# A change to a kernel

A Trainium2 kernel in Tile for eight cores. Each change is traced through the code before it is run; then its result is given, and at the end why.

## The inputs

From the reference program:

~~~python
D_MODEL = 1024
BATCH = 1
SEQ = 2048
DEPTH = 1
GDN_HEADS = 8
GDN_HEAD_DIM = 128
GDN_WIDTH = GDN_HEADS * GDN_HEAD_DIM
GDN_CONV = 4
CHUNK = 64
CONV_WIDTH = 1024
SHORT_CONV = 3
MIX_WIDTH = GDN_WIDTH + CONV_WIDTH
EPS = 1e-6
PROJ_SPLITS = (
    3 * GDN_WIDTH,
    GDN_WIDTH,
    GDN_HEADS,
    GDN_HEADS,
    CONV_WIDTH,
    CONV_WIDTH,
    CONV_WIDTH,
    CONV_WIDTH,
)
PROJ_WIDTH = sum(PROJ_SPLITS)
kernel_name = "hybrid_gdn_shortconv_block"
_drawn_inputs = setup_float32
def setup_float32(seed: int = 0) -> dict:
    key = jax.random.key(0)
    ks = jax.random.split(key, 12)
    f32 = jnp.float32
    x = jax.random.normal(ks[0], (BATCH, SEQ, D_MODEL), f32)
    norm_in_w = 1.0 + 0.02 * jax.random.normal(ks[1], (DEPTH, D_MODEL), f32)
    w_in = jax.random.normal(ks[2], (DEPTH, D_MODEL, PROJ_WIDTH), f32) * D_MODEL ** -0.5
    conv_qkv_w = jax.random.normal(ks[3], (DEPTH, GDN_CONV, 3 * GDN_WIDTH), f32) * GDN_CONV ** -0.5
    A_log = jnp.log(jax.random.uniform(ks[4], (DEPTH, GDN_HEADS), f32, minval=1.0, maxval=16.0))
    dt = jnp.exp(jax.random.uniform(ks[5], (DEPTH, GDN_HEADS), f32,
                                    minval=math.log(1e-3), maxval=math.log(1e-1)))
    dt_bias = dt + jnp.log(-jnp.expm1(-dt))
    gdn_norm_w = 1.0 + 0.02 * jax.random.normal(ks[6], (DEPTH, GDN_HEAD_DIM), f32)
    conv_w = jax.random.normal(ks[7], (DEPTH, SHORT_CONV, CONV_WIDTH), f32) * SHORT_CONV ** -0.5
    conv_b = 0.01 * jax.random.normal(ks[8], (DEPTH, CONV_WIDTH), f32)
    w_out = jax.random.normal(ks[9], (DEPTH, MIX_WIDTH, D_MODEL), f32) * MIX_WIDTH ** -0.5
    final_norm_w = 1.0 + 0.02 * jax.random.normal(ks[10], (D_MODEL,), f32)
    return {"x": x, "norm_in_w": norm_in_w, "w_in": w_in, "conv_qkv_w": conv_qkv_w,
            "A_log": A_log, "dt_bias": dt_bias, "gdn_norm_w": gdn_norm_w,
            "conv_w": conv_w, "conv_b": conv_b, "w_out": w_out,
            "final_norm_w": final_norm_w}
def setup_float32(seed=0):
    import zlib
    import numpy as np
    out = dict(_drawn_inputs(seed))
    spreads = {}
    factors = {'norm_in_w': 2.811, 'gdn_norm_w': 7.763, 'conv_b': 8.0, 'final_norm_w': 2.923}
    for name, (base, spread) in spreads.items():
        noise = np.random.default_rng([zlib.crc32(name.encode()), seed]).standard_normal(out[name].shape)
        drawn = base * np.exp(spread * noise) if base else spread * noise
        out[name] = jnp.asarray(drawn.astype(out[name].dtype))
    for name, factor in factors.items():
        out[name] = (out[name] * factor).astype(out[name].dtype)
    return out
def setup_inputs():
    return {k: jnp.asarray(v).astype(jnp.bfloat16) for k, v in setup_float32(0).items()}
~~~

## The kernel

This version passes the check below. Parts that the changes do not touch are left out, as marked.

~~~python
from concourse import mybir
import concourse.bass as bass
BF = mybir.dt.bfloat16
F32 = mybir.dt.float32
I32 = mybir.dt.int32
AF = mybir.ActivationFunctionType
OP = mybir.AluOpType
GROUPS = [list(range(8))]
EPS = 1e-6
def input_shard_spec():
    return {}
def bc(ap, axis, n):
    u = ap.unsqueeze(axis)
    shp = list(u.shape)
    shp[axis] = n
    return u.to_broadcast(shp)
def kernel(tc, ins, outs):
    nc = tc.nc
    out = outs[0]
    x = ins["x"][0]
    w_in = ins["w_in"][0].rearrange("(k p) c -> p k c", p=128)
    w_out = ins["w_out"][0].rearrange("(k p) c -> p k c", p=128)
    cq = ins["conv_qkv_w"][0]
    cw = ins["conv_w"][0]
    pid = nc.sync.partition_id()
    from contextlib import ExitStack
    with ExitStack() as es:
        cst = es.enter_context(tc.sbuf_pool(name="cst", bufs=1))
        big = es.enter_context(tc.sbuf_pool(name="big", bufs=4))
        wk = es.enter_context(tc.sbuf_pool(name="wk", bufs=2))
# ... lines 31 to 38 stand in the diff
        nc.vector.memset(prn[:], 0.0)
        nc.scalar.dma_start(out=prn[0:8, :], in_=ins["norm_in_w"][0].rearrange("(k p) -> k p", p=128))
        nc.scalar.dma_start(out=prn[8:9, :], in_=ins["gdn_norm_w"][:, :])
        wab = cst.tile([128, 8, 16], BF, name="wab")
        nc.scalar.dma_start(out=wab[:], in_=w_in[:, :, 4096:4112])
        dtb = cst.tile([128, 8], BF, name="dtb")
# ... lines 45 to 51 stand in the diff
        COLS = [0, 1024, 2048, 3072, 6160, 5136, 4112, 7184]
        W = [cst.tile([128, 8, 128], BF, name=f"w{i}") for i in range(8)]
        def loadw(i):
            return nc.sync.dma_start(out=W[i][:], in_=w_in[:, :, bass.ds(pid * 128 + COLS[i], 128)])
        loadw(1)
        loadw(0)
        ji = cst.tile([128, 128], I32, name="ji")
        ii = cst.tile([128, 128], I32, name="ii")
        nc.gpsimd.iota(ji[:], [[0, 128]], base=0, channel_multiplier=1)
        nc.gpsimd.iota(ii[:], [[1, 128]], base=0, channel_multiplier=0)
        xi = cst.tile([128, 128], I32, name="xi")
        nc.vector.tensor_tensor(out=xi[:], in0=ji[:], in1=ii[:], op=OP.bitwise_xor)
        pairi = cst.tile([128, 128], I32, name="pairi")
        identf = cst.tile([128, 128], F32, name="identf")
        nc.vector.tensor_tensor(out=identf[:], in0=ji[:], in1=ii[:], op=OP.is_equal)
        ident = cst.tile([128, 128], BF, name="ident")
        nc.vector.tensor_copy(out=ident[:], in_=identf[:])
        uincl = cst.tile([128, 128], F32, name="uincl")
        nc.vector.tensor_tensor(out=uincl[:], in0=ji[:], in1=ii[:], op=OP.is_le)
        lstr = cst.tile([128, 128], F32, name="lstr")
        nc.vector.tensor_tensor(out=lstr[:], in0=ji[:], in1=ii[:], op=OP.is_gt)
        uinb = cst.tile([128, 128], BF, name="uinb")
        nc.vector.tensor_copy(out=uinb[:], in_=uincl[:])
        ustr = cst.tile([128, 128], F32, name="ustr")
        nc.vector.tensor_tensor(out=ustr[:], in0=ji[:], in1=ii[:], op=OP.is_lt)
        xu = cst.tile([128, 128], F32, name="xu")
        nc.vector.tensor_tensor(out=xu[:], in0=xi[:], in1=ustr[:], op=OP.mult)
        onef = cst.tile([128, 128], F32, name="onef")
        nc.vector.memset(onef[:], 1.0)
        oneb = cst.tile([128, 1], BF, name="oneb")
        nc.vector.memset(oneb[:], 1.0)
        nh = cst.tile([128, 8], F32, name="nh")
        nc.vector.memset(nh[:], -0.5)
        epst = cst.tile([128, 1], F32, name="epst")
        nc.vector.memset(epst[:], EPS)
        pair = cst.tile([128, 128], F32, name="pair")
        nc.vector.tensor_single_scalar(out=pairi[:], in_=xi[:], scalar=63, op=OP.bitwise_and)
        nc.vector.tensor_scalar(out=pair[:], in0=pairi[:], scalar1=0.0, scalar2=None, op0=OP.is_equal)
        gl = []
        for l in range(8):
            t = cst.tile([128, 128], BF, name=f"gge{l}")
            nc.vector.tensor_scalar(out=t[:], in0=xu[:], scalar1=float(2 ** l), scalar2=None, op0=OP.is_ge)
            gl.append(t)
        msk = []
        for l in range(7):
            t = cst.tile([128, 128], BF, name=f"msk{l}")
            nc.vector.tensor_tensor(out=t[:], in0=gl[l][:], in1=gl[l + 1][:], op=OP.subtract)
            msk.append(t)
        E = []
        for l in range(1, 7):
            t = cst.tile([128, 4, 128], BF, name=f"E{l}")
            nc.gpsimd.tensor_copy(out=t[:], in_=bc(ident[:], 1, 4))
            E.append(t)
        pn = ps.tile([128, 32], BF, tag="g", name="pn")
        nc.tensor.transpose(pn[:], prn[:], ident[0:32, 0:32])
        nw = cst.tile([128, 16], F32, name="nw")
        nc.vector.tensor_copy(out=nw[:], in_=pn[:, 0:16])
        gnw = nw[:, 8:9]
        pp = ps.tile([128, 32], BF, tag="g", name="pp")
        nc.tensor.transpose(pp[:], prm[:], ident[0:32, 0:32])
        par_t = cst.tile([128, 32], F32, name="par_t")
        nc.vector.tensor_copy(out=par_t[:], in_=pp[:])
        def cqw(b, j):
            return par_t[:, 8 + j * 3 + b:9 + j * 3 + b]
        def cww(j):
            return par_t[:, 20 + j:21 + j]
# ... lines 118 to 230 stand in the diff
        prevC = [None]
        Sb_prev = [None]
        st = [dict() for _ in range(4)]
        def genA(sb):
            d = st[sb]
            kq = d["kq"] = wk.tile([128, 4, 2, 128], BF, name="kq")
            kT = d["kT"] = wk.tile([128, 4, 128], BF, name="kT")
            vT = d["vT"] = wk.tile([128, 4, 128], BF, name="vT", bufs=1)
            dst = [kq[:, :, 1, :], kT[:], vT[:]]
            for b in (1, 0, 2):
                r = []
                yield from proj(b, sb, r)
                P = wk.tile([128, 515], BF, name=f"P{b}")
                if sb == 0:
                    nc.gpsimd.memset(P[:, 0:3], 0.0)
                else:
                    nc.gpsimd.tensor_copy(out=P[:, 0:3], in_=prevP[b][:, 512:515])
                prevP[b] = P
                nc.scalar.activation(out=P[:, 3:515], in_=r[0][:], func=AF.Copy)
                t = [wk.tile([128, 512], BF, name=f"t{j}") for j in range(4)]
                for j in range(4):
                    nc.vector.tensor_scalar(out=t[j][:], in0=P[:, j:j + 512], scalar1=cqw(b, j), scalar2=None, op0=OP.mult)
                    if j % 2 == 1:
                        yield
                nc.vector.tensor_tensor(out=t[0][:], in0=t[0][:], in1=t[1][:], op=OP.add)
# ... lines 256 to 270 stand in the diff
            return t.rearrange("p n (m e b) -> p n m e b", e=2, b=b)[:, :, :, odd, :]
        def genB(sb):
            d = st[sb]
            kq, kT, vT = d["kq"], d["kT"], d["vT"]
            cs = slice(sb * 4, sb * 4 + 4)
            qT = kq[:, :, 1, :]
            k2 = wk.tile([128, 4, 128], BF, tag="sq", name="k2")
            q2 = wk.tile([128, 4, 128], BF, tag="sq", name="q2")
            nc.scalar.activation(out=k2[:], in_=kT[:], func=AF.Square)
            nc.gpsimd.tensor_tensor(out=q2[:], in0=qT, in1=qT, op=OP.mult)
            qd = wk.tile([128, 4, 128], BF, name="qd")
            nc.gpsimd.tensor_tensor(out=qd[:], in0=qT, in1=EGB[:, cs, :], op=OP.mult)
            yield
            pss = ps.tile([128, 8], F32, tag="g", name="pss")
            for n in range(4):
                mm(pss[:, n:n + 1], k2[:, n, :], oneb[:])
                mm(pss[:, 4 + n:5 + n], q2[:, n, :], oneb[:])
            sq = wk.tile([128, 4], F32, name="sqq")
            nc.vector.tensor_scalar(out=sq[:], in0=pss[:, 4:8], scalar1=EPS, scalar2=128.0 * 128.0 * EPS, op0=OP.add, op1=OP.mult)
            sk = wk.tile([128, 4], F32, name="sk")
            nc.vector.tensor_scalar(out=sk[:], in0=pss[:, 0:4], scalar1=EPS, scalar2=None, op0=OP.add)
            rk = wk.tile([128, 4], F32, name="rk")
            nc.gpsimd.tensor_tensor(out=rk[:], in0=sk[:], in1=nh[:, 0:4], op=OP.pow)
            vk = wk.tile([128, 4, 2, 128], BF, name="vk")
            UAK = wk.tile([128, 4, 3, 128], BF, name="UAK")
            yield
            rc = wk.tile([128, 4], F32, name="rc")
            nc.vector.reciprocal(out=rc[:], in_=sk[:])
            cn = wk.tile([128, 4], F32, name="cn")
            cnb = wk.tile([128, 4], BF, name="cnb")
            ce = wk.tile([128, 4], F32, name="ce")
            cv = wk.tile([128, 4], F32, name="cv")
            nc.vector.scalar_tensor_tensor(out=cnb[:], in0=rc[:], scalar=-1.0, in1=beta[:, cs], op0=OP.mult, op1=OP.mult)
            pcb = ps.tile([128, 4, 128], F32, tag="g", name="pcb")
            for n in range(4):
                mm(pcb[:, n, :], cnb[:, n:n + 1].to_broadcast([128, 128]), ident[:])
            nc.vector.scalar_tensor_tensor(out=cn[:], in0=rc[:], scalar=-1.0, in1=beta[:, cs], op0=OP.mult, op1=OP.mult)
            nc.vector.tensor_tensor(out=ce[:], in0=cn[:], in1=eg3[:, 0, cs], op=OP.mult)
            yield
            nc.vector.tensor_tensor(out=kq[:, :, 0, :], in0=pcb[:], in1=kT[:], op=OP.mult)
            nc.vector.tensor_tensor(out=cv[:], in0=rk[:], in1=beta[:, cs], op=OP.mult)
            yield
            for n2 in range(2):
                pkk = ps.tile([128, 2, 2, 128], F32, tag="g", name="pkk")
                for m in range(2):
                    n = n2 * 2 + m
                    mm(pkk[:, m], kT[:, n, :], kq[:, n])
                nc.vector.tensor_tensor(out=UAK[:, n2 * 2:n2 * 2 + 2, 0:2, :], in0=pkk[:], in1=bc(DT[:, sb * 4 + n2 * 2:sb * 4 + n2 * 2 + 2, :], 2, 2), op=OP.mult)
                yield
            Um = [wk.tile([128, 4, 128], BF, name=f"Um{l}", bufs=1) for l in range(7)]
            R = wk.tile([128, 4, 128], BF, name="R")
            T = wk.tile([128, 4, 128], BF, name="T")
            nc.vector.tensor_tensor(out=Um[0][:], in0=UAK[:, :, 0, :], in1=bc(msk[0][:], 1, 4), op=OP.mult)
            nc.vector.tensor_tensor(out=R[:], in0=Um[0][:], in1=bc(ident[:], 1, 4), op=OP.add)
            for l in range(1, 7):
                nc.gpsimd.tensor_tensor(out=Um[l][:], in0=UAK[:, :, 0, :], in1=bc(msk[l][:], 1, 4), op=OP.mult)
            yield
            nc.vector.transpose(out=T[:].rearrange("p a b -> p (a b)"), in_=R[:].rearrange("p a b -> p (a b)"))
            ptk = ps.tile([128, 2, 4, 128], BF, tag="g", name="ptk")
            for n in range(4):
                nc.tensor.transpose(ptk[:, 0, n, :], kT[:, n, :], ident[:])
                nc.tensor.transpose(ptk[:, 1, n, :], vT[:, n, :], ident[:])
            yield
            for n in range(4):
                nc.scalar.activation(out=UAK[:, n, 2, :], in_=ptk[:, 0, n, :], func=AF.Copy, scale=eg3[:, 1, sb * 4 + n:sb * 4 + n + 1])
                nc.scalar.activation(out=vk[:, n, 1, :], in_=ptk[:, 0, n, :], func=AF.Copy, scale=ce[:, n:n + 1])
                nc.scalar.activation(out=vk[:, n, 0, :], in_=ptk[:, 1, n, :], func=AF.Copy, scale=cv[:, n:n + 1])
                if n % 2 == 1:
                    yield
            for l in range(1, 7):
# ... lines 341 to 343 left out
                pe_ = ps.tile([128, 4, nb, b], F32, tag="lev", bufs=1, name="pe_")
                for n in range(4):
                    mm(pe_[:, n], Um[l][:, n, :], par(T[:], l, 0)[:, n])
                idb = bc(ident[:].rearrange("p (m e b) -> p m e b", e=2, b=b)[:, :, 0, :], 1, 4)
                nc.vector.tensor_tensor(out=par(Et[:], l, 0), in0=pe_[:], in1=idb, op=OP.add)
                yield
                ptr = ps.tile([128, 2, 4, nb, b], F32, tag="levtr", bufs=1, name="ptr")
                for n in range(4):
                    if l < 6:
                        mm(ptr[:, 1, n], R[:, n, :], par(Et[:], l, 0)[:, n])
                for n in range(4):
                    mm(ptr[:, 0, n], Et[:, n, :], par(R[:], l, 1)[:, n])
                if l < 6:
                    nc.scalar.activation(out=par(T[:], l, 0).rearrange("p n m b -> p (n m) b"), in_=ptr[:, 1].rearrange("p n m b -> p (n m) b"), func=AF.Copy)
                nc.scalar.activation(out=par(R[:], l, 1).rearrange("p n m b -> p (n m) b"), in_=ptr[:, 0].rearrange("p n m b -> p (n m) b"), func=AF.Copy)
                yield
            uw = wk.tile([128, 4, 2, 128], BF, name="uw")
            for n2 in range(2):
                puw = ps.tile([128, 2, 2, 128], F32, tag="g", name="puw")
                for m in range(2):
                    n = n2 * 2 + m
                    mm(puw[:, m], R[:, n, :], vk[:, n])
                nc.scalar.activation(out=uw[:, n2 * 2:n2 * 2 + 2], in_=puw[:], func=AF.Copy)
                yield
            QP = wk.tile([128, 4, 128], BF, name="QP")
            MT = wk.tile([128, 4, 128], BF, name="MT")
            for n2 in range(2):
                pqm = ps.tile([128, 2, 2, 128], F32, tag="g", name="pqm")
                s2 = slice(n2 * 2, n2 * 2 + 2)
                for m in range(2):
                    n = n2 * 2 + m
                    mm(pqm[:, m], uw[:, n, 1, :], UAK[:, n, 1:3, :])
                nc.vector.tensor_tensor(out=QP[:, s2, :], in0=pqm[:, :, 0, :], in1=qd[:, s2, :], op=OP.add)
                nc.scalar.activation(out=MT[:, s2, :], in_=pqm[:, :, 1, :], func=AF.Copy)
                yield
            d.update(sq=sq, UAK=UAK, uw=uw, QP=QP, MT=MT)
        def genC(sb):
            d = st[sb]
            UAK, uw, QP, MT = d["UAK"], d["uw"], d["QP"], d["MT"]
            po = ps.tile([128, 4, 128], F32, tag="o", bufs=1, name="po")
            for n in range(4):
                c = sb * 4 + n
                Sb = Sb_prev[0]
                if c < 15:
                    pS = ps.tile([128, 128], F32, tag="S", bufs=1, name="pS")
                    mm(pS[:], UAK[:, n, 2, :], uw[:, n, 0, :], start=True, stop=(c == 0))
                    Sn = wk.tile([128, 128], BF, name="Sn")
                    if c == 0:
                        nc.vector.tensor_copy(out=Sn[:], in_=pS[:])
                        nc.vector.tensor_copy(out=Sf[:], in_=pS[:])
                    else:
                        mm(pS[:], MT[:, n, :], Sb[:], start=False, stop=True)
                        nc.vector.scalar_tensor_tensor(out=Sn[:], in0=Sf[:], scalar=eg3[:, 2, c:c + 1], in1=pS[:], op0=OP.mult, op1=OP.add)
                        nc.vector.scalar_tensor_tensor(out=Sf[:], in0=Sf[:], scalar=eg3[:, 2, c:c + 1], in1=pS[:], op0=OP.mult, op1=OP.add)
                    Sb_prev[0] = Sn
                mm(po[:, n, :], uw[:, n, 0, :], UAK[:, n, 1, :], start=True, stop=(c == 0))
                if c > 0:
                    mm(po[:, n, :], Sb[:], QP[:, n, :], start=False, stop=True)
                yield
            sz = d["sz"]
            o2 = wk.tile([128, 4, 128], BF, tag="sq", name="o2")
            nc.scalar.activation(out=o2[:], in_=po[:], func=AF.Square)
            oz = wk.tile([128, 512], BF, name="oz", bufs=1)
            nc.vector.scalar_tensor_tensor(out=oz[:], in0=po[:].rearrange("p a b -> p (a b)"), scalar=gnw, in1=sz[:], op0=OP.mult, op1=OP.mult)
            yield
            pso = ps.tile([128, 8], F32, tag="g", name="pso")
            for n in range(4):
                mm(pso[:, n:n + 1], o2[:, n, :], oneb[:])
            mo = wk.tile([128, 4], F32, name="mo")
            nc.vector.tensor_tensor(out=mo[:], in0=pso[:, 0:4], in1=d["sq"][:], op=OP.add)
            yield
            ro = wk.tile([128, 4], F32, name="ro")
            nc.gpsimd.tensor_tensor(out=ro[:], in0=mo[:], in1=nh[:, 0:4], op=OP.pow)
            rob = wk.tile([128, 4], BF, name="rob")
            nc.vector.tensor_scalar(out=rob[:], in0=ro[:], scalar1=float(128.0 ** 0.5), scalar2=None, op0=OP.mult)
            yield
            pro = ps.tile([128, 512], F32, tag="g", name="pro")
            for n in range(4):
# ... lines 422 to 429 stand in the diff
            hc = wk.tile([128, 512], BF, name="hc", bufs=1)
            nc.scalar.activation(out=hc[:], in_=r[0][:], func=AF.Copy)
            yield from proj(5, sb, r)
            C = wk.tile([128, 514], BF, name="C")
            if sb == 0:
                nc.gpsimd.memset(C[:, 0:2], 0.0)
            else:
                nc.gpsimd.tensor_copy(out=C[:, 0:2], in_=prevC[0][:, 512:514])
            prevC[0] = C
            nc.vector.tensor_tensor(out=C[:, 2:514], in0=r[1][:], in1=hc[:], op=OP.mult)
            yield
            t = [wk.tile([128, 512], BF, name=f"ct{j}", tag=f"t{j}") for j in range(3)]
            nc.vector.tensor_scalar(out=t[0][:], in0=C[:, 0:512], scalar1=cww(0), scalar2=cbb, op0=OP.mult, op1=OP.add)
            nc.vector.tensor_scalar(out=t[1][:], in0=C[:, 1:513], scalar1=cww(1), scalar2=None, op0=OP.mult)
            yield
            nc.vector.tensor_scalar(out=t[2][:], in0=C[:, 2:514], scalar1=cww(2), scalar2=None, op0=OP.mult)
            nc.vector.tensor_tensor(out=t[0][:], in0=t[0][:], in1=t[1][:], op=OP.add)
            yield
            nc.vector.tensor_tensor(out=t[0][:], in0=t[0][:], in1=t[2][:], op=OP.add)
            yield from proj(6, sb, r)
            y = wk.tile([128, 512], BF, name="y", bufs=1)
# ... lines 451 to 461 stand in the diff
                inc = cc.remote_dma_broadcast_einops(dst[:], src[:], remote_sem=recv, rearrange="R P S F -> S P R F")
                cc.wait_inc(recv, inc, acquire=[dst[:]])
        def send_out(og, yo, name):
            with tc.collective(replica_groups=GROUPS, shared_outs=[og[:]], sems=1, stream=name) as cc:
                (recv,) = cc.sems
                inc = cc.remote_dma_broadcast_einops(og[:], yo, remote_sem=recv, repeat="R p f -> S p R f")
                cc.wait_inc(recv, inc, acquire=[og[:]])
        def rms_scale(total_ap):
            s2 = wk.tile([128, 1], F32, name="s2")
            nc.vector.tensor_scalar(out=s2[:], in0=total_ap, scalar1=1.0 / 1024, scalar2=EPS, op0=OP.mult, op1=OP.add)
# ... lines 472 to 501 stand in the diff
                for r in range(8):
                    for hf in range(2):
                        mm(p[hf * 64:hf * 64 + 64, :], src[:, r, :], wo[:, base + r, hf * 512:hf * 512 + 512], start=(base == 8 and r == 0), stop=(base == 0 and r == 7))
# ... lines 505 to 511 stand in the diff
            pt1 = ps.tile([128, 1], F32, tag="g", name="pt1")
            mm(pt1[:], pair[:], s1[:])
            s3 = rms_scale(pt1[:])
            yield
            yo = wk.tile([128, 512], BF, tag="yo", name="yo2", bufs=1)
            nc.vector.scalar_tensor_tensor(out=yo[:], in0=yt[:], scalar=s3[:], in1=fnw2[:], op0=OP.mult, op1=OP.mult)
# ... lines 518 to 524 stand in the diff
            while live:
                live.sort(key=lambda e: (e[1] + 0.5) / e[2])
                e = live[0]
                try:
                    next(e[0])
                    e[1] += 1
                except StopIteration:
                    live.remove(e)
# ... lines 533 to 543 stand in the diff
~~~

## The check

Each version is built for the chip and then run in the instruction-level simulator with its race detector on. The run must end, and the outputs must be finite and agree with the reference within bounds. A version can fail by a data race, a semaphore race, a deadlock, NaN or inf, wrong values, a read of memory that it has not written, or a refusal by the build. The simulator fills memory that was never written with NaN and refuses most reads of bytes that still belong to an earlier tile. Tile gives a tile its slot at its first write; tiles of one tag take their slots in the order in which the code first writes them, while other ready work may be reordered; a deadlock over slots is found when the kernel is built. The race detector takes semaphore waits and drains, with what follows from them, as order. Queue order serves between TensorE's matmuls and transposes, except in the row-tile case below; on another engine it does not order a compute instruction's write after an earlier compute instruction's read, whatever the distance. It also counts as data races, when nothing orders them, two engines on one PSUM bank and 32-partition quadrant, reads included; two matmuls from different row tiles of one tiling mode into one bank and quadrant; and two Pool instructions in which different Q7 cores both read or both write the same 16 partitions, the cores being counted from each operand's start partition. A wait on an engine's compute instruction covers its earlier compute instructions. Most reads of SBUF or PSUM bytes last written under another tensor's name are refused, padding included.

## Change 1, to the kernel above

~~~diff
--- before.py
+++ after.py
@@ -31,8 +31,14 @@
         ps = es.enter_context(tc.psum_pool(name="ps", bufs=2))
         def mm(o, l, r, start=True, stop=True, **kw):
             return nc.tensor.matmul(o, lhsT=l, rhs=r, start=start, stop=stop, **kw)
-        xt = [cst.tile([128, 1024], BF, name="xt0"), wk.tile([128, 1024], BF, tag="yt", name="xt1", bufs=1)]
-        nc.sync.dma_start(out=xt[0][:], in_=x[bass.ds(pid * 128, 128), :])
+        warm = cst.tile([128, 1], F32, name="warm")
+        nc.vector.memset(warm[:], 0.0)
+        nc.scalar.activation(out=warm[:], in_=warm[:], func=AF.Softplus)
+        xt = [wk.tile([128, 1024], BF, tag="yt", name="xt0", bufs=1), wk.tile([128, 1024], BF, tag="oz", name="xt1", bufs=1)]
+        def loadx(h):
+            for s in range(2):
+                nc.sync.dma_start(out=xt[h][s * 64:s * 64 + 64, :], in_=x[bass.ds(pid * 64 + (2 * h + s) * 512, 64), :])
+        loadx(0)
         prm = cst.tile([32, 128], BF, name="prm")
         nc.vector.memset(prm[:], 0.0)
         prn = cst.tile([32, 128], BF, name="prn")
@@ -45,7 +51,7 @@
         nc.scalar.dma_start(out=dtb[:], in_=ins["dt_bias"][:, :].to_broadcast([128, 8]))
         alg = cst.tile([128, 8], BF, name="alg")
         nc.scalar.dma_start(out=alg[:], in_=ins["A_log"][:, :].to_broadcast([128, 8]))
-        nc.sync.dma_start(out=xt[1][:], in_=x[bass.ds(pid * 128 + 1024, 128), :])
+        loadx(1)
         nc.sync.dma_start(out=prm[8:20, :], in_=cq[:, :].rearrange("j (b c) -> j b c", b=3)[:, :, bass.ds(pid * 128, 128)])
         nc.sync.dma_start(out=prm[20:23, :], in_=cw[:, bass.ds(pid * 128, 128)])
         nc.sync.dma_start(out=prm[23:24, :], in_=ins["conv_b"][:, bass.ds(pid * 128, 128)])
@@ -118,113 +124,121 @@
         cbb = par_t[:, 23:24]
         ss = cst.tile([128, 2], F32, name="ss")
         rstd = cst.tile([128, 2], F32, name="rstd")
-        mine = [cst.tile([128, 8, 128], BF, name=f"mine{h}") for h in range(2)]
-        ev = [[big.tile([128, 8, 4, 128], BF, tag="big", name=f"ev{h}{g}") for g in range(2)] for h in range(2)]
+        mine = [cst.tile([128, 2, 8, 64], BF, name=f"mine{h}") for h in range(2)]
+        ev = [big.tile([128, 8, 8, 64], BF, tag="big", name=f"ev{s}") for s in range(4)]
         junk = cst.tile([128, 1024], BF, name="junk")
         pg = ps.tile([128, 2, 16], F32, tag="o", bufs=1, name="pg")
-        mine_inst = [[None, None], [None, None]]
-        def gather(h, g):
-            sl = slice(4 * g, 4 * g + 4)
-            with tc.collective(replica_groups=GROUPS, shared_outs=[ev[h][g][:]], sems=1, stream=f"ag{h}{g}") as cc:
+        mine_inst = []
+        def order(inst, dep, sync=True):
+            tc.add_manual_dep(inst.ins, dep.ins.name, mybir.DependencyInfo(mybir.DependencyClass.Sync if sync else mybir.DependencyClass.NoSync, mybir.DependencyReason.DATA), reason="order")
+        def gather(s, dep=None):
+            with tc.collective(replica_groups=GROUPS, shared_outs=[ev[s][:]], sems=1, stream=f"ag{s}") as cc:
                 (recv,) = cc.sems
-                inc = cc.remote_dma_broadcast_einops(ev[h][g][:].rearrange("p r k t -> p r (k t)"), mine[h][:, sl, :].rearrange("p k t -> p (k t)"), remote_sem=recv, repeat="R p f -> S p R f")
-                cc.wait_inc(recv, inc, acquire=[ev[h][g][:]])
+                inc = cc.remote_dma_broadcast_einops(ev[s][:].rearrange("p r k t -> p r (k t)"), mine[s // 2][:, s % 2].rearrange("p k t -> p (k t)"), remote_sem=recv, repeat="R p f -> S p R f")
+                cc.wait_inc(recv, inc, acquire=[ev[s][:]])
         for h in range(2):
             nc.scalar.activation(out=junk[:], in_=xt[h][:], func=AF.Square, accum_out=ss[:, h:h + 1])
-            nc.scalar.activation(out=rstd[:, h:h + 1], in_=ss[:, h:h + 1], func=AF.Sqrt, scale=1.0 / 1024, bias=epst[:])
-            nc.vector.reciprocal(out=rstd[:, h:h + 1], in_=rstd[:, h:h + 1])
+            nc.vector.tensor_scalar(out=ss[:, h:h + 1], in0=ss[:, h:h + 1], scalar1=1.0 / 1024, scalar2=EPS, op0=OP.mult, op1=OP.add)
+            nc.gpsimd.tensor_tensor(out=rstd[:, h:h + 1], in0=ss[:, h:h + 1], in1=nh[:, 0:1], op=OP.pow)
             xs = wk.tile([128, 1024], BF, tag="yo", name="xs", bufs=1)
             nc.vector.tensor_scalar(out=xs[:], in0=xt[h][:], scalar1=rstd[:, h:h + 1], scalar2=None, op0=OP.mult)
             pt = ps.tile([128, 8, 128], BF, tag="g", name="pt")
             for kb in range(8):
                 nc.tensor.transpose(pt[:, kb, :], xs[:, kb * 128:(kb + 1) * 128], ident[:])
-            for g in range(2):
-                sl = slice(4 * g, 4 * g + 4)
-                mine_inst[h][g] = nc.vector.tensor_tensor(out=mine[h][:, sl, :], in0=pt[:, sl, :], in1=bc(nw[:, sl], 2, 128), op=OP.mult)
-                if h == 0:
-                    gather(h, g)
+            for s in range(2):
+                mine_inst.append(nc.vector.tensor_tensor(out=mine[h][:, s], in0=pt[:, :, s * 64:s * 64 + 64], in1=bc(nw[:, 0:8], 2, 64), op=OP.mult))
+                if h == 0 and s == 0:
+                    gather(0)
             for kb in range(8):
-                mm(pg[:, h, :], mine[h][:, kb, :], wab[:, kb, :], start=(kb == 0), stop=(kb == 7))
+                for s in range(2):
+                    mm(pg[s * 64:s * 64 + 64, h, :], mine[h][:, s, kb, :], wab[:, kb, :], start=(kb == 0), stop=(kb == 7))
         negA = cst.tile([128, 8], F32, name="negA")
         pre = cst.tile([128, 2, 8], F32, name="pre")
         gsend = cst.tile([128, 8, 2, 2], F32, name="gsend")
         gall = cst.tile([128, 8, 2, 2], F32, name="gall")
         nc.vector.tensor_tensor(out=pre[:], in0=pg[:, :, 8:16], in1=bc(dtb[:], 1, 2), op=OP.add)
-        nc.scalar.activation(out=pre[:], in_=pre[:], func=AF.Softplus)
+        sp = nc.scalar.activation(out=pre[:], in_=pre[:], func=AF.Softplus)
         th = cst.tile([128, 2, 8], F32, name="th")
+        order(nc.scalar.activation(out=negA[:], in_=alg[:], func=AF.Exp), sp, False)
         nc.scalar.activation(out=th[:], in_=pg[:, :, 0:8], func=AF.Tanh, scale=0.5)
-        nc.scalar.activation(out=negA[:], in_=alg[:], func=AF.Exp)
+        gi = nc.vector.scalar_tensor_tensor(out=gsend[:, :, :, 1].rearrange("p s h -> p h s"), in0=pre[:], scalar=-1.0, in1=bc(negA[:], 1, 2), op0=OP.mult, op1=OP.mult)
         nc.vector.tensor_scalar(out=gsend[:, :, :, 0].rearrange("p s h -> p h s"), in0=th[:], scalar1=0.5, scalar2=0.5, op0=OP.mult, op1=OP.add)
-        nc.vector.scalar_tensor_tensor(out=gsend[:, :, :, 1].rearrange("p s h -> p h s"), in0=pre[:], scalar=-1.0, in1=bc(negA[:], 1, 2), op0=OP.mult, op1=OP.mult)
         with tc.collective(replica_groups=GROUPS, shared_outs=[gall[:]], sems=1, stream="gate") as cc:
             (recv,) = cc.sems
             inc = cc.remote_dma_broadcast_einops(gall[:].rearrange("p r h k -> p r (h k)"), gsend[:].rearrange("p r h k -> p r (h k)"), remote_sem=recv, rearrange="R P S F -> S P R F")
             cc.wait_inc(recv, inc, acquire=[gall[:]])
-        gather(1, 0)
-        gather(1, 1)
-        def after(inst, dep):
-            tc.add_manual_dep(inst.ins, dep.ins.name, mybir.DependencyInfo(mybir.DependencyClass.Sync, mybir.DependencyReason.DATA), reason="order")
-        after(loadw(2), mine_inst[0][1])
-        loadw(3)
-        after(loadw(4), mine_inst[1][1])
-        for i in range(5, 8):
+        gather(1)
+        order(loadw(2), mine_inst[0])
+        order(loadw(3), gi)
+        for i in range(4, 8):
             loadw(i)
-        fnw = cst.tile([128, 1024], BF, name="fnw")
-        nc.sync.dma_start(out=fnw[:], in_=ins["final_norm_w"][:].unsqueeze(0).to_broadcast([128, 1024]))
-        fnw2 = cst.tile([128, 512], BF, name="fnw2")
-        xr = [cst.tile([128, 512], BF, name=f"xr{q}") for q in range(2)]
-        for hf in range(2):
-            pr, sl = slice(hf * 64, hf * 64 + 64), slice(hf * 512, hf * 512 + 512)
-            nc.sync.dma_start(out=fnw2[pr, :], in_=ins["final_norm_w"][sl].unsqueeze(0).to_broadcast([64, 512]))
-            for q in range(2):
-                nc.sync.dma_start(out=xr[q][pr, :], in_=x[bass.ds(pid * 64 + 1024 + q * 512, 64), sl])
-        wo = cst.tile([128, 16, 1024], BF, name="wo")
-        for i in range(4):
-            nc.sync.dma_start(out=wo[:, 4 * i:4 * i + 4, :], in_=w_out[:, 4 * i:4 * i + 4, :])
+        def late_loads(dep):
+            fnw2 = cst.tile([128, 512], BF, name="fnw2")
+            xr = [cst.tile([128, 512], BF, name=f"xr{q}") for q in range(4)]
+            wo = cst.tile([128, 16, 1024], BF, name="wo")
+            for i in (2, 3, 0, 1):
+                order(nc.sync.dma_start(out=wo[:, 4 * i:4 * i + 4, :], in_=w_out[:, 4 * i:4 * i + 4, :]), dep)
+            for hf in range(2):
+                pr, sl = slice(hf * 64, hf * 64 + 64), slice(hf * 512, hf * 512 + 512)
+                order(nc.sync.dma_start(out=fnw2[pr, :], in_=ins["final_norm_w"][sl].unsqueeze(0).to_broadcast([64, 512])), dep)
+                for q in range(4):
+                    order(nc.sync.dma_start(out=xr[q][pr, :], in_=x[bass.ds(pid * 64 + q * 512, 64), sl]), dep)
+            return fnw2, xr, wo
         beta = cst.tile([128, 16], F32, name="beta")
         gv = cst.tile([128, 16], F32, name="gv")
-        nc.vector.tensor_copy(out=beta[:].rearrange("p (h r) -> p h r", h=2), in_=gall[:, :, :, 0].rearrange("p r h -> p h r"))
-        nc.vector.tensor_copy(out=gv[:].rearrange("p (h r) -> p h r", h=2), in_=gall[:, :, :, 1].rearrange("p r h -> p h r"))
-        pgc = ps.tile([128, 3, 16], F32, tag="g", name="pgc")
-        mm(pgc[:, 0, :], uincl[:], gv[:])
-        mm(pgc[:, 1, :], lstr[:], gv[:])
-        mm(pgc[:, 2, :], onef[:], gv[:])
-        eg3 = cst.tile([128, 3, 16], F32, name="eg3")
-        nc.scalar.activation(out=eg3[:], in_=pgc[:], func=AF.Exp)
-        last_exp = [None]
         DT = cst.tile([128, 16, 128], BF, name="DT")
         EGB = cst.tile([128, 16, 128], BF, name="EGB")
-        for sb in range(4):
-            pd = ps.tile([128, 4, 128], F32, tag="g", name="pd")
-            pe = ps.tile([128, 4, 128], F32, tag="lev", bufs=1, name="pe")
-            for n in range(4):
-                c = sb * 4 + n
-                lg = wk.tile([128, 128], F32, name="lg")
-                nc.vector.tensor_scalar(out=lg[:], in0=lstr[:], scalar1=gv[:, c:c + 1], scalar2=None, op0=OP.mult)
-                mm(pd[:, n, :], lg[:], uincl[:])
-                mm(pe[:, n, :], gv[:, c:c + 1].to_broadcast([128, 128]), uincl[:])
-            dtmp = wk.tile([128, 4, 128], BF, tag="sq", name="dtmp")
-            nc.scalar.activation(out=dtmp[:], in_=pd[:], func=AF.Exp)
-            last_exp[0] = nc.scalar.activation(out=EGB[:, sb * 4:sb * 4 + 4, :], in_=pe[:], func=AF.Exp)
-            nc.vector.tensor_tensor(out=DT[:, sb * 4:sb * 4 + 4, :], in0=dtmp[:], in1=bc(uinb[:], 1, 4), op=OP.mult)
+        eg3 = cst.tile([128, 3, 16], F32, name="eg3")
+        gc = cst.tile([128, 16], F32, name="gc")
+        exps = []
+        def genG():
+            pgp = ps.tile([128, 2, 2, 4, 2], F32, tag="g", name="pgp")
+            for h in range(2):
+                for s in range(2):
+                    for e in range(2):
+                        q = slice(s * 64, s * 64 + 64)
+                        mm(pgp[e * 64:e * 64 + 64, h, s], identf[q, q], gall[q, e::2, h, :])
+            nc.vector.tensor_copy(out=gv[:].rearrange("p (h s m) -> p h s m", h=2, s=2), in_=pgp[:, :, :, :, 1])
+            nc.vector.tensor_copy(out=beta[:].rearrange("p (h s m) -> p h s m", h=2, s=2), in_=pgp[:, :, :, :, 0])
+            pgc = ps.tile([128, 3, 16], F32, tag="g", name="pgc")
+            mm(pgc[:, 0, :], uincl[:], gv[:])
+            mm(pgc[:, 1, :], lstr[:], gv[:])
+            mm(pgc[:, 2, :], onef[:], gv[:])
+            nc.vector.tensor_copy(out=gc[:], in_=pgc[:, 0, :])
+            exps.append(nc.scalar.activation(out=eg3[:], in_=pgc[:], func=AF.Exp))
+            yield
+            for sb in range(4):
+                cs = slice(sb * 4, sb * 4 + 4)
+                pe = ps.tile([128, 4, 128], F32, tag="g", name="pe")
+                for n in range(4):
+                    c = sb * 4 + n
+                    mm(pe[:, n, :], gv[:, c:c + 1].to_broadcast([128, 128]), uincl[:])
+                dm = wk.tile([128, 4, 128], F32, tag="dm", name="dm", bufs=1)
+                for n in range(4):
+                    c = sb * 4 + n
+                    nc.vector.tensor_scalar(out=dm[:, n, :], in0=pe[:, n, :], scalar1=gc[:, c:c + 1], scalar2=0.0, op0=OP.subtract, op1=OP.min)
+                dtmp = wk.tile([128, 4, 128], BF, tag="sq", name="dtmp")
+                exps.append(nc.scalar.activation(out=EGB[:, cs, :], in_=pe[:], func=AF.Exp))
+                exps.append(nc.scalar.activation(out=dtmp[:], in_=dm[:], func=AF.Exp))
+                nc.vector.tensor_tensor(out=DT[:, cs, :], in0=dtmp[:], in1=bc(uinb[:], 1, 4), op=OP.mult)
+                yield
+        def silu(out, in_):
+            act = nc.scalar.activation(out=out, in_=in_, func=AF.Silu)
+            for e in exps:
+                order(act, e, False)
         Sf = cst.tile([128, 128], F32, name="Sf")
-        NT = [128, 64, 64]
-        mixo = [cst.tile([128, 8, NT[q]], BF, name=f"mixo{q}") for q in range(3)]
-        mixc = [cst.tile([128, 8, NT[q]], BF, name=f"mixc{q}") for q in range(3)]
-        allo = [cst.tile([128, 8, NT[q]], BF, name=f"allo{q}") for q in range(3)]
-        allc = [cst.tile([128, 8, NT[q]], BF, name=f"allc{q}") for q in range(3)]
+        mixo = [cst.tile([128, 8, 64], BF, name=f"mixo{q}") for q in range(4)]
+        mixc = [cst.tile([128, 8, 64], BF, name=f"mixc{q}") for q in range(4)]
+        allo = [cst.tile([128, 8, 64], BF, name=f"allo{q}") for q in range(4)]
+        allc = [cst.tile([128, 8, 64], BF, name=f"allc{q}") for q in range(4)]
         def mixslice(m, sb):
-            if sb < 2:
-                t = m[0][:, sb * 4:sb * 4 + 4, :]
-            else:
-                t = m[sb - 1][:]
-            return t.rearrange("p s t -> p (s t)")
+            return m[sb][:].rearrange("p s t -> p (s t)")
+        proj_last = [None]
         def proj(blk, sb, res):
-            h, r0 = sb // 2, (sb % 2) * 4
             p = ps.tile([128, 512], F32, tag="proj", name="pj")
             res.append(p)
             for kb in range(8):
-                mm(p[:], W[blk][:, kb, :], ev[h][kb // 4][:, r0:r0 + 4, kb % 4, :], start=(kb == 0), stop=(kb == 7))
+                proj_last[0] = mm(p[:], W[blk][:, kb, :], ev[sb][:, :, kb, :], start=(kb == 0), stop=(kb == 7))
                 if kb % 2 == 1:
                     yield
         prevP = [None, None, None]
@@ -256,15 +270,13 @@
                 nc.vector.tensor_tensor(out=t[2][:], in0=t[2][:], in1=t[3][:], op=OP.add)
                 yield
                 nc.vector.tensor_tensor(out=t[0][:], in0=t[0][:], in1=t[2][:], op=OP.add)
-                act = nc.scalar.activation(out=dst[b], in_=t[0][:].rearrange("p (n t) -> p n t", n=4), func=AF.Silu)
-                if sb == 0 and b == 1:
-                    tc.add_manual_dep(act.ins, last_exp[0].ins.name, mybir.DependencyInfo(mybir.DependencyClass.NoSync, mybir.DependencyReason.DATA), reason="table")
+                silu(dst[b], t[0][:].rearrange("p (n t) -> p n t", n=4))
                 yield
         def genZ(sb):
             r = []
             yield from proj(3, sb, r)
             sz = st[sb]["sz"] = wk.tile([128, 512], BF, name="sz")
-            nc.scalar.activation(out=sz[:], in_=r[0][:], func=AF.Silu)
+            silu(sz[:], r[0][:])
             yield
         def par(t, l, odd):
             b = 2 ** l
@@ -422,8 +434,7 @@
                 mm(pro[:, n * 128:n * 128 + 128], rob[:, n:n + 1].to_broadcast([128, 128]), ident[:])
             nc.vector.tensor_tensor(out=mixslice(mixo, sb), in0=pro[:], in1=oz[:], op=OP.mult)
             yield
-            if sb > 0:
-                a2a(allo[sb - 1], mixo[sb - 1], f"ao{sb}")
+            a2a(allo[sb], mixo[sb], f"ao{sb}")
         def genD(sb):
             r = []
             yield from proj(4, sb, r)
@@ -451,11 +462,10 @@
             nc.vector.tensor_tensor(out=y[:], in0=r[2][:], in1=t[0][:], op=OP.mult)
             yield from proj(7, sb, r)
             szc = wk.tile([128, 512], BF, name="szc", bufs=1)
-            nc.scalar.activation(out=szc[:], in_=r[3][:], func=AF.Silu)
+            silu(szc[:], r[3][:])
             nc.vector.tensor_tensor(out=mixslice(mixc, sb), in0=y[:], in1=szc[:], op=OP.mult)
             yield
-            if sb > 0:
-                a2a(allc[sb - 1], mixc[sb - 1], f"ac{sb}")
+            a2a(allc[sb], mixc[sb], f"ac{sb}")
         def a2a(dst, src, name):
             with tc.collective(replica_groups=GROUPS, shared_outs=[dst[:]], sems=1, stream=name) as cc:
                 (recv,) = cc.sems
@@ -472,30 +482,6 @@
             s3 = wk.tile([128, 1], F32, name="s3")
             nc.gpsimd.tensor_tensor(out=s3[:], in0=s2[:], in1=nh[:, 0:1], op=OP.pow)
             return s3
-        def genO0():
-            yt = wk.tile([128, 1024], F32, tag="yt", name="yt", bufs=1)
-            for hf in range(2):
-                p = ps.tile([128, 512], F32, tag="proj", name="pout")
-                sl = slice(hf * 512, hf * 512 + 512)
-                for r in range(16):
-                    src = allc[0] if r < 8 else allo[0]
-                    mm(p[:], src[:, r % 8, :], wo[:, (r + 8) % 16, sl], start=(r == 0), stop=(r == 15))
-                    if r % 2 == 1:
-                        yield
-                nc.vector.tensor_tensor(out=yt[:, sl], in0=p[:], in1=xt[0][:, sl], op=OP.add)
-                yield
-            s1 = wk.tile([128, 1], F32, name="s1")
-            nc.scalar.activation(out=junk[:], in_=yt[:], func=AF.Square, accum_out=s1[:])
-            s3 = rms_scale(s1[:])
-            yield
-            yo = wk.tile([128, 1024], BF, tag="yo", name="yo", bufs=1)
-            for hf in range(2):
-                sl = slice(hf * 512, hf * 512 + 512)
-                nc.vector.scalar_tensor_tensor(out=yo[:, sl], in0=yt[:, sl], scalar=s3[:], in1=fnw[:, sl], op0=OP.mult, op1=OP.mult)
-                og = big.tile([128, 8, 512], BF, tag="big", name=f"og{hf}")
-                send_out(og, yo[:, sl], f"og{hf}")
-                nc.sync.dma_start(out=out[0, 0:1024, sl].rearrange("(r p) d -> p r d", p=128), in_=og[:])
-                yield
         def genO(q):
             p = ps.tile([128, 512], F32, tag="proj", name="pout")
             for src, base in ((allc[q], 8), (allo[q], 0)):
@@ -505,7 +491,7 @@
                     if r % 2 == 1:
                         yield
             yt = wk.tile([128, 512], F32, tag="yt", name="yt2", bufs=1)
-            nc.vector.tensor_tensor(out=yt[:], in0=p[:], in1=xr[q - 1][:], op=OP.add)
+            nc.vector.tensor_tensor(out=yt[:], in0=p[:], in1=xr[q][:], op=OP.add)
             s1 = wk.tile([128, 1], F32, name="s1")
             nc.scalar.activation(out=junk[:, 0:512], in_=yt[:], func=AF.Square, accum_out=s1[:])
             yield
@@ -518,7 +504,7 @@
             og = big.tile([128, 8, 512], BF, tag="big", name=f"ogq{q}")
             send_out(og, yo[:], f"ogq{q}")
             for hf in range(2):
-                nc.sync.dma_start(out=out[0, 512 + q * 512:1024 + q * 512, hf * 512:hf * 512 + 512].rearrange("(r p) d -> p r d", p=64), in_=og[hf * 64:hf * 64 + 64, :, :])
+                nc.sync.dma_start(out=out[0, q * 512:q * 512 + 512, hf * 512:hf * 512 + 512].rearrange("(r p) d -> p r d", p=64), in_=og[hf * 64:hf * 64 + 64, :, :])
             yield
         def run(*gens):
             live = [[g, 0, n] for g, n in gens]
@@ -533,11 +519,21 @@
         def seq(*gs):
             for g in gs:
                 yield from g
-        nA, nZ, nB, nC, nD, nO0, nO = 27, 5, 26, 8, 23, 21, 11
-        run((genA(0), nA))
+        nA, nZ, nB, nC, nD, nO, nG = 27, 5, 26, 8, 23, 11, 5
+        def genA0():
+            n = 0
+            for _ in genA(0):
+                n += 1
+                if n == 5:
+                    gather(2)
+                if n == 10:
+                    gather(3)
+                yield
+        run((genG(), nG), (genA0(), nA))
+        fnw2, xr, wo = late_loads(proj_last[0])
         run((genB(0), nB), (seq(genA(1), genZ(0), genD(0)), nA + nZ + nD))
         run((genB(1), nB), (genC(0), nC), (seq(genA(2), genZ(1), genD(1)), nA + nZ + nD))
-        run((genB(2), nB), (genC(1), nC), (seq(genA(3), genZ(2), genD(2)), nA + nZ + nD))
-        run((genB(3), nB), (genC(2), nC), (seq(genZ(3), genD(3), genO0()), nZ + nD + nO0))
-        run((genC(3), nC), (genO(1), nO))
-        run((genO(2), nO))
+        run((genB(2), nB), (genC(1), nC), (seq(genA(3), genO(0), genZ(2), genD(2)), nA + nZ + nD + nO))
+        run((genB(3), nB), (genC(2), nC), (seq(genO(1), genZ(3), genD(3)), nZ + nD + nO))
+        run((genC(3), nC), (genO(2), nO))
+        run((genO(3), nO))
~~~

### Trace

1. Hunks in order.
   - Setup: a `warm` activation; `xt` moves to tags "yt" and "oz" of `wk`, loaded in 64-row halves by `loadx`.
   - Front: `mine` becomes [128,2,8,64], `ev` becomes four [128,8,8,64] tiles of tag "big"; `rstd` comes from a Pool pow; `pg` is written in 64-partition halves.
   - Gates: reordered activations, `gather(1)` after the gate exchange, manual deps on the weight loads, and `late_loads`.
   - New `genG`: PSUM tile `pgp`, then `gc`, `dm`, `DT`, `EGB`.
   - `silu` helper; `mixo`/`mixc`/`allo`/`allc` become four tiles of 64 tokens; `proj` reads `ev[sb]`.
   - `genC`/`genD` always call `a2a`; `genO0` goes; `genO(q)` covers q = 0..3; the schedule at the end changes.

2. Token layout. `loadx(h)` puts rows `pid*64 + (2h+s)*512` on partitions s*64..s*64+63. After the transpose, `pt[:, :, s*64:s*64+64]` is [128,8,64], matching `mine[h][:, s]` and `bc(nw[:, 0:8], 2, 64)`. `gather(s)` sends `mine[s//2][:, s%2]`, 512 elements, into `ev[s]` at rank r. `proj` reads `ev[sb][:, :, kb, :]`, [128,8,64], N = 512, token r*64+t of block sb. The sequence order is right.

3. Are reads ahead of writes possible at `ev`? `genA0` issues `gather(2)` at its 5th step and `gather(3)` at its 10th; `genA(0)` reads only `ev[0]`, and `ev[2]` is first read by `genA(2)` in a later `run`. `mine[1]` is fully written before. This closes on the call order.

4. Slots of "big" (8192 bytes each, bufs=4): ev0..ev3, then ogq0..ogq3. ogq0 needs `ev[0]` free: its last reader is `genD(0)` in the second run; `genO(0)` is in the fourth. ogq1 needs `genD(1)`, in the third run; `genO(1)` is in the fifth. ogq2 needs `genD(2)`, fourth run; `genO(2)` is in the sixth. ogq3 needs `genD(3)`, fifth run; `genO(3)` is last. No cycle is seen. Tags "yt" (xt0, then yt2) and "oz" (xt1, then oz) have their x readers in the front loop, and the residual now reads `xr[q]`.

5. `pg`: `mm(pg[s*64:s*64+64, h, :], mine[h][:, s, kb, :], ...)` has K = 128, so both halves span all rows and differ only in column tile, 0 and 64. The two open groups lie in quadrants 0-1 and 2-3. By the Trainium skill's PSUM page, zero regions are per bank and quadrant, and different column tiles may share a bank on disjoint partitions. For h = 1 the `start` clears bits but not the finished data of h = 0. Sound.

6. `genG`, first matmuls. `pgp` is [128,2,2,4,2] F32: 128 bytes per partition, one bank of tag "g". Values first: `identf[q, q]` is 64x64, and the output is pgp[e*64+t, h, s, m, k] = gall[s*64+t, 2m+e, h, k]. Chunk h*8+s*4+m at partition e*64+t is token (2m+e)*64+t of block 2h+s, so the values are as wanted.

7. Which part of the array does each take? Operands on partitions s*64.. have K = 64, so the row tile starts at 64*s; the output on e*64.. puts the column tile at 64*e. First trips:
   - h=0, s=0, e=0: row tile 0, quadrants 0-1, bytes 0-31.
   - h=0, s=0, e=1: row tile 0, quadrants 2-3.
   - h=0, s=1, e=0: row tile 64, quadrants 0-1, bytes 32-63.
   - h=0, s=1, e=1: row tile 64, quadrants 2-3.
   - h=1, s=0, e=0: row tile 0 again, quadrants 0-1; the last, h=1, s=1, e=1, is row tile 64, quadrants 2-3.
   
   The first and third are different row tiles of one 64x64 tiling mode, writing one bank and the same two quadrants.

8. Does anything order them? Both read `identf` and `gall`, ready once the gate exchange has been waited on, and no other engine's instruction stands between the eight in their dataflow. Both write the one tile `pgp`, and the order on TensorE is queue order alone; Tile gives nothing more for these two TensorE writes into a bank. That queue order does not serve across row tiles. The Trainium skill's PSUM page says different row tiles cannot access one bank at once, that software must synchronise them, and that such pairs were measured to raise PSUM_COLLISION or give silently wrong sums. The disjoint columns do not help, since the conflict is by bank and quadrant. Under the check this is a data race by definition.

9. Is there an earlier stop at build? PSUM tags: g 2, proj 2, o 1, lev 1, levtr 1, S 1, eight banks, as before. SBUF: `fnw` (2048), the `xt0` constant (2048), half of "yt" (2048) and `lg` (1024) go; two more `xr` (2048), `dm` (2048), 1024 more for "oz", and small tiles arrive; the total falls. `dm` takes one PSUM input with an SBUF pointer scalar, legal on VectorE. Pow on Pool reads SBUF only.

10. Remaining places. `dm` = G_j − G_p from `pe` and `gc`, clipped at 0 and masked by `uinb`, equals the old `pd` exponent where the mask is one. `pe` is read by VectorE and ScalarE, two engines on one bank, which Tile's bank tracking serialises. `genO(q)` writes rows q*512 + r*64 + p, matching `xr[q]` and the exchange. `genO` uses K = 128, hence only column tiles. `genC(0)`'s `a2a` precedes `genO(0)`.

11. Weighing: layouts, slots and schedule hold. The one fault is in `genG`, met on every schedule before any output: matmuls from row tiles 0 and 64 into the same bank and quadrants of `pgp` with no wait between. The forecast is a data race reported there.

Verdict before the run: it fails with a data race (chance of passing: 5 in 100).

### Result

The version failed with a data race.

~~~text
concourse.bass_interp.WorkerRaceCondition: Worker process crashed during simulation: 1 (exit code 1), 2 (exit code 1), 3 (exit code 1), 5 (exit code 1), 6 (exit code 1), 7 (exit code 1), 8 (exit code 1)
Worker 1 raised bass_rust.PsumBankConflict: PSUM bank conflict (core 0): PE WRITE(pgp_363) and the earlier PE WRITE(pgp_363) both use PSUM bank 0, partitions 0-31, and nothing orders them: the earlier instruction is PE instruction #163 and engine PE is only synchronized with PE instructions through #132. PSUM collision: two Tensor Engine matmuls from different row tiles (stationary operands at SBUF partitions 0 and 64, tiling mode 64x64) write the same PSUM bank quadrant (partitions 0-63 and 0-63) without ordering. The PE array runs different row tiles of one tiling mode concurrently; on trn2  [cut]
Prior Instruction I-364 :  PE Matmult wait:S[DMAHOSTGEN0_88]>=64 out=[dt.float32@pgp_363_set:[[32, 64], [1, 8]]] in=[dt.float32@gall_306_set:[[32, 64], [8, 4], [1, 2]], dt.float32@identf_149_set:[[128, 64], [1, 64]]] start_tensor_calc=True stop_tensor_calc=True tile_size=(64, 64) tile_position=(0, 0)  layer=timed_kernel
Current Instruction I-366 :  PE Matmult out=[dt.float32@pgp_363_set+8:[[32, 64], [1, 8]]] in=[dt.float32@gall_306_set+2048:[[32, 64], [8, 4], [1, 2]], dt.float32@identf_149_set+8256:[[128, 64], [1, 64]]] start_tensor_calc=True stop_tensor_calc=True tile_size=(64, 64) tile_position=(64, 0)  layer=timed_kernel
Prior Instruction Traceback:
File "kernel.py", line 532, in kernel
run((genG(), nG), (genA0(), nA))
File "kernel.py", line 515, in run
next(e[0])
File "kernel.py", line 200, in genG
mm(pgp[e * 64:e * 64 + 64, h, s], identf[q, q], gall[q, e::2, h, :])
File "kernel.py", line 33, in mm
return nc.t
~~~

## Trying a fix

Steps 7 and 8 found this fault: I-364, tile_position=(0, 0), is h=0, s=0, e=0, and I-366, tile_position=(64, 0), is h=0, s=1, e=0. Both write `pgp`, PSUM bank 0, partitions 0-63, without ordering. A full-height contraction removes the row tiles.

~~~diff
--- before.py
+++ after.py
@@ -198,5 +198,5 @@
                     for e in range(2):
                         q = slice(s * 64, s * 64 + 64)
-                        mm(pgp[e * 64:e * 64 + 64, h, s], identf[q, q], gall[q, e::2, h, :])
+                        mm(pgp[e * 64:e * 64 + 64, h, s], identf[:, q], gall[:, e::2, h, :])
             nc.vector.tensor_copy(out=gv[:].rearrange("p (h s m) -> p h s m", h=2, s=2), in_=pgp[:, :, :, :, 1])
             nc.vector.tensor_copy(out=beta[:].rearrange("p (h s m) -> p h s m", h=2, s=2), in_=pgp[:, :, :, :, 0])
~~~

Column t of `identf[:, q]` holds a single one, at partition s*64+t, so each product keeps its value while K becomes 128. All eight matmuls then span every row and differ only in column tile, as those into `pg` do, so queue order serves. The 64 added terms are zero times finite values of `gall`, which is wholly received. No tile or byte is added. The remaining risk is a second fault later in the new schedule or exchanges. Chance of passing: 84 in 100.

The patched version passed the check.

The pass confirms that the full-height contraction removes the reported race and that no second fault stood behind it in the check; the patched version was not run on a chip. It cures the fault: with K = 128 none of the eight matmuls into `pgp` takes a row tile of its own. One PSUM tile per s would also serve, but was not tried.

## Why change 1 failed

The deciding rule is on the Trainium skill's PSUM page: matmuls of different row tiles of one tiling mode must be synchronised before they write one bank and quadrant, and queue order does not do that. Before the change the gates reached `gv` and `beta` through two VectorE copies of `gall`, so these products did not exist. A chip is exposed too: the page reports error 1004 for such pairs at four or more fp32 columns per matmul, and each here writes eight.

The trace in hindsight. Steps 7 and 8 decided it, and both hold: step 7 found the two row tiles on the same quadrants, step 8 that only queue order separates them.

Recounted: `pgp` takes 2·2·4·2·4 = 128 bytes per partition, the s offset is 8 floats or 32 bytes, and the PSUM tags come to 2+2+1+1+1+1 = 8 banks.

The patched version keeps the slots, layouts and schedule of steps 2 to 5, 9 and 10, so the check accepts those together. Step 9's list comes to 7168 bytes per partition gone against 5120 and the small `warm` and `gc` arriving, so its fall holds.

To carry over. When a change makes matmuls contract over slices of 32 or 64 partitions that start in different row tiles of one tiling mode, check whether two of them write the same PSUM bank and quadrant: queue order does not order different row tiles, and disjoint columns do not separate them.
